# A change to a kernel

A Trainium2 kernel in raw Bass. Each change is traced through the code before it is run; then its result is given, and at the end why.

## The inputs

From the reference program:

~~~python
D_MODEL = 1024
BATCH = 1
SEQ = 1024
DEPTH = 1
N_MEM = 256
MLA_HEADS = 8
MLA_NOPE = 64
MLA_ROPE = 32
MLA_V = 64
MLA_Q_RANK = 256
MLA_KV_RANK = 128
MLA_WIDTH = MLA_HEADS * MLA_V
RET_HEADS = 4
RET_DK = 128
RET_DV = 128
RET_CHUNK = 128
RET_WIDTH = RET_HEADS * RET_DV
X_HEADS = 4
X_HEAD_DIM = D_MODEL // X_HEADS
D_FF = 2816
CONV_W = 3
Q_BLOCK = 128
ROPE_THETA = 10000.0
EPS = 1e-6
IN_WIDTH = MLA_Q_RANK + MLA_KV_RANK + MLA_ROPE + 2 * RET_HEADS * RET_DK + 2 * RET_WIDTH + 2 * D_MODEL
kernel_name = "hybrid_mla_retention_gated_block"
_drawn_inputs = setup_inputs
def setup_inputs(seed: int = 0) -> dict:
    key = jax.random.key(seed)
    ks = jax.random.split(key, 32)
    f32 = jnp.float32
    L = DEPTH
    def w(k, shape, fan_in):
        return jax.random.normal(k, shape, f32) * (fan_in ** -0.5)
    def gain(k, shape):
        return 1.0 + 0.05 * jax.random.normal(k, shape, f32)
    x = jax.random.normal(ks[0], (BATCH, SEQ, D_MODEL), f32)
    mem = jax.random.normal(ks[1], (BATCH, N_MEM, D_MODEL), f32)
    positions = jnp.broadcast_to(jnp.arange(SEQ, dtype=jnp.int32)[None, :], (BATCH, SEQ))
    return {
        "x": x,
        "mem": mem,
        "positions": positions,
        "g_mix": gain(ks[2], (L, D_MODEL)),
        "w_in": w(ks[3], (L, D_MODEL, IN_WIDTH), D_MODEL),
        "b_gate": 0.01 * jax.random.normal(ks[4], (L, 2 * D_MODEL), f32),
        "g_q_lat": gain(ks[5], (L, MLA_Q_RANK)),
        "w_uq": w(ks[6], (L, MLA_Q_RANK, MLA_HEADS * (MLA_NOPE + MLA_ROPE)), MLA_Q_RANK),
        "g_kv_lat": gain(ks[7], (L, MLA_KV_RANK)),
        "w_ukv": w(ks[8], (L, MLA_KV_RANK, MLA_HEADS * (MLA_NOPE + MLA_V)), MLA_KV_RANK),
        "w_proj_mla": w(ks[9], (L, MLA_WIDTH, D_MODEL), MLA_WIDTH),
        "g_ret": gain(ks[10], (L, RET_WIDTH)),
        "w_proj_ret": w(ks[11], (L, RET_WIDTH, D_MODEL), RET_WIDTH),
        "w_out": w(ks[12], (L, D_MODEL, D_MODEL), D_MODEL),
        "g_cross": gain(ks[13], (L, D_MODEL)),
        "g_mem": gain(ks[14], (L, D_MODEL)),
        "w_xq": w(ks[15], (L, D_MODEL, D_MODEL), D_MODEL),
        "w_xkv": w(ks[16], (L, D_MODEL, 2 * D_MODEL), D_MODEL),
        "w_xo": w(ks[17], (L, D_MODEL, D_MODEL), D_MODEL),
        "g_ffn": gain(ks[18], (L, D_MODEL)),
        "w_up": w(ks[19], (L, D_MODEL, 2 * D_FF), D_MODEL),
        "w_conv": w(ks[20], (L, CONV_W, 2 * D_FF), CONV_W),
        "b_conv": 0.01 * jax.random.normal(ks[21], (L, 2 * D_FF), f32),
        "w_down": w(ks[22], (L, D_FF, D_MODEL), D_FF),
        "g_final": gain(ks[23], (D_MODEL,)),
    }
def setup_inputs(seed=0):
    import zlib
    import numpy as np
    out = dict(_drawn_inputs(seed))
    spreads = {}
    factors = {'b_gate': 8.0,
     'g_q_lat': 8.0,
     'g_kv_lat': 8.0,
     'g_ret': 3.153,
     'g_cross': 8.0,
     'g_mem': 6.977,
     'b_conv': 51.949,
     'g_ffn': 8.0}
    for name, (base, spread) in spreads.items():
        noise = np.random.default_rng([zlib.crc32(name.encode()), seed]).standard_normal(out[name].shape)
        drawn = base * np.exp(spread * noise) if base else spread * noise
        out[name] = __import__('jax').numpy.asarray(drawn.astype(out[name].dtype))
    for name, factor in factors.items():
        out[name] = (out[name] * factor).astype(out[name].dtype)
    return out
~~~

## The kernel

This version passes the check below. Parts that the changes do not touch are left out, as marked.

~~~python
import numpy as np
import concourse.bass as bass
from concourse import mybir
from contextlib import ExitStack
D = 1024
T = 1024
P = 128
H2 = 512
KB = D // P
NT = T // P
CH = H2 // P
NMEM = 256
MB = NMEM // P
RH = 4
RDK = 128
MH = 8
NOPE, ROPE, DV = 64, 32, 64
QK = NOPE + ROPE
QR, KVR = 256, 128
QB = QR // P
XH, XD = 4, 256
FF = 2816
FB = FF // P
# ... lines 24 to 36 left out
SLOTS = 4
RAWS = 2
XR = 4
# ... lines 40 to 46 left out
def starts(sizes):
    at, n = {}, 0
    for name, size in sizes:
# ... lines 50 to 61 stand in the diff
SM0, NSMALL = starts(SMALL)
R64, R16 = RDK // 2, ROPE // 2
NF = R64 + R16
CN0, NCONST = starts((("ident", 128), ("tri", 128), ("mask", 128), ("ones", 128), ("inv", NF), ("xi", RH),
                      ("zeta", RH), ("ginv", RH), ("gC", RH), ("eps", 1)))
def build(nc, x, mem, pos, slabs, small, const, out):
# ... lines 68 to 71 left out
    def place(kb, specs):
        with ExitStack() as st:
            if kb:
                st.enter_context(nc.sbuf_tensor(f"below_{specs[0][0]}", [P, int(kb * 256)], f32))
            return [st.enter_context(nc.sbuf_tensor(n, s, f32r if r else f32)) for n, s, r in specs]
    def at_least(eng, s, v):
        if not (isinstance(v, int) and v <= 0):
            eng.wait_ge(s, v)
    def apart(eng, *of):
        if not all(isinstance(v, int) for v in of):
            eng.nop(nofuse=True)
    with ctx:
# ... lines 84 to 87 left out
        raw = sb("raw", [P, RAWS, 1024])
        wh = sb("wh", [P, SLOTS, 1024], f32r)
        wl = sb("wl", [P, SLOTS, 1024], f32r)
        sm = sb("sm", [P, NSMALL])
        cn = sb("cn", [P, NCONST])
# ... lines 93 to 95 left out
        posi = sb("posi", [P, NT], i32)
# ... lines 97 to 100 left out
        mst = sb("mst", [P, 3, MB])
        amax, aneg, asum, ainv = (sb(n, [P, 2, CH]) for n in ("amax", "aneg", "asum", "ainv"))
        ps = ctx.enter_context(nc.psum_tensor("ps", [P, 8, H2], f32))
        uh, ul = place(0, [("uh", [P, KB, T], 1), ("ul", [P, KB, T], 1)])
        xs, ang, kk, junk = place(64, [("xs", [P, NT, D], 0), ("ang", [P, NT, NF], 0), ("kk", [P, NT, NF], 0),
                                       ("junk", [P, D], 0)])
# ... lines 107 to 122 left out
        vrh, vrl, qrow, qr1, qr2 = place(0, [("vrh", [P, NT, MH * DV], 1), ("vrl", [P, NT, MH * DV], 1),
# ... lines 124 to 130 left out
        (xtile,) = place(64, [("xtile", [P, XR, D], 0)])
# ... lines 132 to 136 left out
        acc, rbc, sq, ach, acl = place(128, [("acc", [P, 2, H2], 0), ("rbc", [P, 2, H2], 0), ("sq", [P, 2, H2], 0),
# ... lines 138 to 148 stand in the diff
        f0h, f0l = place(64, [("f0h", [P, KB, H2], 1), ("f0l", [P, KB, H2], 1)])
        f1h, f1l = place(0, [("f1h", [P, KB, H2], 1), ("f1l", [P, KB, H2], 1)])
        (hs,) = place(148, [("hs", [P, 2, T], 0)])
# ... lines 152 to 158 left out
        ident = cn[:, CN0["ident"]:CN0["ident"] + P]
# ... lines 160 to 162 left out
        def smc(name, i=0):
            return col(sm, SM0[name], i)
        def cnc(name, i=0):
            return col(cn, CN0[name], i)
        def blk(t, i, lo=0, hi=T):
            return t[:, i, lo:hi] if isinstance(i, int) else t[:, ds(i, 1), lo:hi].rearrange("p a n -> p (a n)")
        def half(b):
            return slice(b * H2, (b + 1) * H2)
# ... lines 171 to 176 stand in the diff
        for name in ("ld0 ld1 w_hi w_kv_hi w_ready w_used par done0 done1 free0 free1 "
                     "x_ld0 x_ld1 x_ld2 x_ld3 x_ld4 x_ld5 x_ld6 x_ld7 x_sq x_std x_rs x_row xT_t xT_hi xT_lo "
                     "cst angs sinr sins "
                     "rows_qk rot_t rot t_qk qk_hi qk_lo kr_hi kr_lo rows_v v_hi v_lo s_t s_m s_hi s_lo kv_t r_st gn_rc "
                     "r_hi r_lo y_t gn_st var std yn_done yT_t yg_done y_hi y_lo "
# ... lines 182 to 190 stand in the diff
        d_done, d_free = (S["done0"], S["done1"]), (S["free0"], S["free1"])
# ... lines 192 to 209 stand in the diff
        @block.gpsimd
        def _(pool):
# ... lines 212 to 218 stand in the diff
                pool.wait_ge(S[f"ld{j % RAWS}"], 16 * (SLOTS // RAWS * i + j // RAWS + 1))
                if not isinstance(i, int) or i > 0:
                    pool.wait_ge(S["w_used"], SLOTS * (i - 1) + j + 1)
                apart(pool, i)
                pool.tensor_scalar(wh[:, j, :], raw[:, j % RAWS, :], 1.0, None, ALU.mult).then_inc(S["w_hi"], 1)
# ... lines 224 to 236 stand in the diff
                l = pe.matmul(o, lh, rh, start=start, stop=False)
                if freed:
                    l.then_inc(S["w_used"], freed)
                if extra:
                    extra()
                pe.matmul(o, lh, rl, start=False, stop=False)
                return pe.matmul(o, ll, rh, start=False, stop=stop)
            def wslot(j, k, n=P, at=0, width=None):
                c = k * (width or n) + at
                return wh[:, j, c:c + n], wl[:, j, c:c + n]
            def dense(j, s, u, nk, act, width=P, at=0, m=P, freed=1, first=True, between=(None, None),
                      ready=None):
                if first:
                    pe.wait_ge(S["w_ready"], s + 1)
                for b in range(2):
                    at_least(pe, d_free[b], u)
                    for k in range(nk):
                        if ready:
                            ready(k, b)
                        l = mm3(ps[0:m, b, :], *wslot(j, k, m, at, width), *act(k, b), k == 0, k == nk - 1,
                                freed if first and b == k == 0 else 0)
                    l.then_inc(d_done[b], 1)
                    if between[b]:
                        between[b]()
            def dense_late(j, s, u, nk, act, ready):
                pe.wait_ge(S["w_ready"], s + 1)
                for ks in (range(nk - 1), (nk - 1,)):
                    for b in range(2):
# ... lines 265 to 269 left out
                        if nk - 1 in ks:
                            l.then_inc(d_done[b], 1)
# ... lines 272 to 290 stand in the diff
                        l = pe.transpose(ps[:, bank, j * P:(j + 1) * P], zz[:, c:c + P], ident)
                l.then_inc(S["rows_qk"], 1)
            def back_qk(h, u):
                pe.wait_ge(S["rot"], 2 * h + u + 1)
                for bank, rr in ((2, rq), (3, rk)):
                    for j in range(CH):
# ... lines 297 to 303 stand in the diff
                    l = pe.transpose(ps[:, 4, j * P:(j + 1) * P], zv[:, c:c + P], ident)
# ... lines 305 to 338 left out
            def between(h, last=False):
# ... lines 340 to 342 left out
                return (
                    (lambda: (old(back_y, 0), old(back_qk, 1)), lambda: (old(rows_v, 1), old(scores, 1))),
# ... lines 345 to 356 stand in the diff
                for j in range(4):
                    dense(j, SLAB0["ga"] + 4 * i + j, USE0["ga"] + 4 * i + j, KB, of(uh, ul))
            pe.wait_ge(S["y_lo"], 2 * RH)
# ... lines 360 to 489 left out
            for w in range(NW):
# ... lines 491 to 496 left out
                if w and w % CH == 0:
# ... lines 498 to 504 stand in the diff
                    else:
                        pe.wait_ge(d_free[b], USE0["xt"] + t)
# ... lines 507 to 535 left out
            def first_dense(n, s, u, act_):
                def ready(k, b):
# ... lines 538 to 544 left out
            for j in range(1, 4):
                dense(j, SLAB0["xq"] + j, USE0["xq"] + j, KB, halves(g0h, g0l, g1h, g1l))
# ... lines 547 to 586 stand in the diff
                    c = (t % 2) * NMEM
# ... lines 588 to 594 stand in the diff
                at_least(pe, S["xa_l"], v)
                for k in range(MB):
                    for t in range(CH):
# ... lines 598 to 620 stand in the diff
# ... lines 621 to 650 left out
            for t in range(NT):
                for b in range(2):
# ... lines 653 to 655 left out
                    l.then_inc(d_done[b], 1)
# ... lines 657 to 659 left out
# ... lines 660 to 686 stand in the diff
                else:
                    copy((zq, zk, zv)[j][:, half(b)], ps[:, b, :]).then_inc(d_free[b], 1)
            def kr_hi(h, u):
                act.wait_ge(S["rot"], 2 * h + u + 1)
                copy(krh[:, :], rk[:, :]).then_inc(S["kr_hi"], 1)
# ... lines 692 to 848 left out
            for w in range(NW):
# ... lines 850 to 859 left out
# ... lines 860 to 866 stand in the diff
            for t in range(NT):
                for b in range(2):
                    act.wait_ge(d_done[b], USE0["xt"] + t + 1)
                    copy(hT[:, CH * b:CH * (b + 1), t * P:(t + 1) * P],
# ... lines 871 to 877 stand in the diff
                        act.dma_start(mrb[:, m, :], s_mr[m]).then_inc(S[f"mr_ld{m}"], 16)
            for m in range(KB):
                for b in range(2):
                    act.wait_ge(S["mix_m"], 2 * m + b + 1)
                    copy(mih[:, m, half(b)], sab[:, m % 2, half(b)]).then_inc(S["mix_hi"], 1)
                if m + 2 < KB:
# ... lines 884 to 890 stand in the diff
                    act.wait_ge(S["o_ac"], 2 * KB * n + 2 * m + b - 1)
                apart(act, m)
                act.activation(sq_[:, b, :], blk(h_, m, b * H2, (b + 1) * H2), ACT.Square).then_inc(S["o_sq"], 1)
                if gh is not None and b == 0:
                    copy(blk(gh, m, 0, H2), blk(h_, m, 0, H2), scale=smc(gname, m)).then_inc(S["o_gh"], 1)
# ... lines 896 to 898 left out
            def rms(n):
                act.wait_ge(S["ss_t"], n + 1)
                act.activation(rsm[:, :, :], ps[:, 2, 0:2 * NT].rearrange("p (t c) -> p t c", c=2), ACT.Sqrt,
                               scale=1.0 / D, bias=cnc("eps")).then_inc(S["ss_s"], 1)
# ... lines 903 to 913 left out
            act.wait_ge(d_done[1], USE0["out"] + KB)
            for m in range(KB):
                copy(g1h[:, m, :], hT[:, m, H2:T], scale=smc("g_cross", m)).then_inc(S["g1_h"], 1)
# ... lines 917 to 970 stand in the diff
                for t in range(CH):
                    bank = 2 + t // 2 if v % 2 == 0 else 4 + t // 2
                    c = (t % 2) * NMEM
                    l = act.activation(pr[:, v % 2, t, :], ps[:, bank, c:c + NMEM], ACT.Exp, scale=XD ** -0.5,
                                       bias=aneg[:, v % 2, t:t + 1], accum_out=asum[:, v % 2, t:t + 1])
                l.then_inc(S["xa_e"], 1)
            def xa_hi(v):
                act.wait_ge(S["xa_t"], v + 1)
                copy(xph[:, v % 2, :], ps[:, 6:8, :].rearrange("p a n -> p (a n)")).then_inc(S["xa_h"], 1)
            def xo_hi(v):
                j, u = divmod(v, 2)
                for b in range(2):
# ... lines 983 to 997 stand in the diff
                    square(1, m, b, USE0["xo"], hF, sq, f0h, "g_ffn")
                if m + 2 < KB:
                    act.dma_start(hs[:, m % 2, :], s_h[m + 2]).then_inc(S[f"hs_ld{m % 2}"], 16)
            acc_hi(1, acc, ach)
            act.wait_ge(d_done[1], USE0["xo"] + KB)
# ... lines 1003 to 1053 left out
        def _(dve):
            def lo(o, full, h_):
                return dve.tensor_tensor(o, full, h_.bitcast(f32), ALU.subtract)
            def stt(o, a, s_, b_, op0, op1):
                return dve.scalar_tensor_tensor(out=o, in0=a, scalar=s_, in1=b_, op0=op0, op1=op1)
            dve.wait_ge(S["par"], 48)
# ... lines 1060 to 1066 stand in the diff
                dve.wait_ge(S["x_rs"], b + 1)
# ... lines 1068 to 1078 stand in the diff
                ins.then_inc(S["angs"], 1)
# ... lines 1080 to 1153 left out
            def norm_y(h, u):
# ... lines 1155 to 1167 left out
                for j in range(CH):
                    l = dve.tensor_scalar(yn[:, j * P:(j + 1) * P], ps[:, 6, j * P:(j + 1) * P], mvv[:, j, 0:1],
                                          rsd[:, 1, j:j + 1], ALU.subtract, ALU.mult)
                l.then_inc(S["yn_done"], 1)
# ... lines 1172 to 1178 stand in the diff
                dve.wait_ge(S["y_hi"], w + 1)
                lo(blk(ytl, h, u * H2, (u + 1) * H2), t1[:, :], blk(yth, h, u * H2, (u + 1) * H2)).then_inc(
# ... lines 1181 to 1351 left out
                    dve.tensor_tensor(a_, a_, mrb[:, m % 2, half(b)], ALU.add).then_inc(S["mix_m"], 1)
# ... lines 1353 to 1392 left out
            def xq_block(m):
                for b in range(2):
                    dve.wait_ge(d_done[b], USE0["xq"] + m + 1)
                    dve.tensor_tensor(xf[:, b, :], ps[:, b, :], rbc[:, b, :], ALU.mult).then_inc(
                        d_free[b], 1)
# ... lines 1398 to 1429 stand in the diff
                at_least(dve, S["xa_e"], v - 1)
# ... lines 1431 to 1449 left out
            def xo_lo(v):
                j, u = divmod(v, 2)
                for b in range(2):
                    dve.wait_ge(S["xo_h"], 2 * v + b + 1)
# ... lines 1454 to 1460 stand in the diff
                    xa_max(v + 1)
# ... lines 1462 to 1533 left out
def weight_slabs(w_in, w_uq, w_ukv, w_proj_mla, w_proj_ret, w_out, w_xq, w_xkv, w_xo, w_up, w_down):
    out = np.zeros((NSLAB, P, 1024), np.float32)
    n = 0
    def put(w):
        nonlocal n
        k, m = w.shape
        out[n, :, :k // P * m] = w.reshape(k // P, P, m).transpose(1, 0, 2).reshape(P, -1)
# ... lines 1541 to 1546 stand in the diff
    for m in range(KB):
# ... lines 1548 to 1555 left out
    kv = w_ukv.reshape(KVR, MH, NOPE + DV)
    put(kv[:, :, :NOPE].reshape(KVR, -1))
# ... lines 1558 to 1565 stand in the diff
        for c in range(c0, c0 + g):
# ... lines 1567 to 1590 left out
    small = {"g_mix": a(g_mix)[0], "g_cross": a(g_cross)[0], "g_ffn": a(g_ffn)[0], "g_final": a(g_final),
             "g_mem": a(g_mem)[0], "b_gate": a(b_gate)[0], "g_q_lat": a(g_q_lat)[0], "g_kv_lat": a(g_kv_lat)[0],
             "g_ret": a(g_ret)[0], "cw0": w_conv[0], "cw1": w_conv[1], "cw2": w_conv[2], "b_conv": a(b_conv)[0]}
# ... lines 1594 to 1607 left out
~~~

## The check

Each version is built for the chip and then run in the instruction-level simulator with its race detector on. The run must end, and the outputs must be finite and agree with the reference within bounds. A version can fail by a data race, a semaphore race, a deadlock, NaN or inf, wrong values, a read of memory that it has not written, or a refusal by the build. The simulator fills memory that was never written with NaN and refuses most reads of bytes that still belong to an earlier tile.

## Change 1, to the kernel above

~~~diff
--- before.py
+++ after.py
@@ -50,12 +50,12 @@
         at[name] = n
         n += size
     return at, n
-SLAB0, FF_SLAB0 = starts((("ret", 4 * RH), ("ga", KB), ("gr", 2 * KB), ("lat", 4), ("mla", 4), ("mix", KB // 2),
-                          ("out", KB), ("xq", KB), ("xkv", 2 * KB), ("xo", KB)))
+SLAB0, FF_SLAB0 = starts((("xkv", 2 * KB), ("ret", 4 * RH), ("ga", KB), ("gr", 2 * KB), ("lat", 4), ("mla", 4), ("mix", KB // 2),
+                          ("out", KB), ("xq", KB), ("xo", KB)))
 NSLAB = FF_SLAB0 + sum(2 * g + KB for g in FGROUPS)
 assert NSLAB % SLOTS == 0 and all(v % SLOTS == 0 for v in SLAB0.values())
-USE0, FF_USE0 = starts((("ret", 4 * RH), ("ga", KB), ("gr", 2 * KB), ("lat", 4), ("qrow", NT), ("vrow", NT // 2),
-                        ("xt", NT), ("mix", KB), ("out", KB), ("xq", KB), ("xkv", KB), ("xa", 2 * XH), ("xo", KB)))
+USE0, FF_USE0 = starts((("xk", KB // 2), ("xv", 1), ("ret", 4 * RH), ("ga", KB), ("gr", 2 * KB), ("lat", 4), ("qrow", NT), ("vrow", NT // 2),
+                        ("xt", NT), ("mix", KB), ("out", KB), ("xq", KB), ("xa", 2 * XH), ("xo", KB)))
 FIN_USE0 = FF_USE0 + sum(2 * g + KB for g in FGROUPS)
 SMALL = (("g_mix", 8), ("g_cross", 8), ("g_ffn", 8), ("g_final", 8), ("g_mem", 8), ("b_gate", 16), ("g_q_lat", 2),
          ("g_kv_lat", 1), ("g_ret", 4), ("cw0", 44), ("cw1", 44), ("cw2", 44), ("b_conv", 44))
@@ -138,11 +138,14 @@
                                              ("ach", [P, 2, H2], 1), ("acl", [P, 2, H2], 1)])
         (xqh,) = place(0, [("xqh", [P, KB, T], 1)])
         (xql,) = place(96, [("xql", [P, KB, T], 1)])
-        xf, mrow = place(148, [("xf", [P, 2, H2], 0), ("mrow", [P, MB, D], 0)])
-        mkh, mkl, mvh, mvl = place(32, [("mkh", [P, KB, NMEM], 1), ("mkl", [P, KB, NMEM], 1),
-                                        ("mvh", [P, MB, D], 1), ("mvl", [P, MB, D], 1)])
-        mth, mtl, vT = place(64, [("mth", [P, KB, NMEM], 1), ("mtl", [P, KB, NMEM], 1),
-                                  ("vT", [P, 2, NMEM], 0)])
+        (xf,) = place(148, [("xf", [P, 2, H2], 0)])
+        (mrow,) = place(0, [("mrow", [P, MB, D], 0)])
+        mth, mtl, mkh, mkl, mvh, mvl = place(105.5, [
+            ("mth", [P, KB, NMEM], 1), ("mtl", [P, KB, NMEM], 1), ("mkh", [P, KB, NMEM], 1),
+            ("mkl", [P, KB, NMEM], 1), ("mvh", [P, MB, D], 1), ("mvl", [P, MB, D], 1)])
+        (kj0,) = place(128, [("kj0", [P, 2, 2, NMEM], 1)])
+        kj1, vj0, vj1 = place(136, [("kj1", [P, 2, 2, NMEM], 1), ("vj0", [P, 2, MB, XD], 1),
+                                    ("vj1", [P, 2, MB, XD], 1)])
         pr, xph, xpl = place(64, [("pr", [P, 2, CH, NMEM], 0), ("xph", [P, 2, MB * H2], 1),
                                   ("xpl", [P, 2, MB * H2], 1)])
         (hF,) = place(32, [("hF", [P, KB, T], 0)])
@@ -171,6 +174,8 @@
         s_ga = nc.dram_tensor("s_ga", (KB, P, T), f32, kind="Internal").ap()
         s_mr = nc.dram_tensor("s_mr", (KB, P, T), f32, kind="Internal").ap()
         s_h = nc.dram_tensor("s_h", (KB, P, T), f32, kind="Internal").ap()
+        s_k = nc.dram_tensor("s_k", (2, P, KB, NMEM), f32, kind="Internal").ap()
+        s_v = nc.dram_tensor("s_v", (2, P, MB, D), f32, kind="Internal").ap()
         def row(t, i):
             return t[i] if isinstance(i, int) else t[ds(i, 1)].rearrange("a p n -> (a p) n")
         S = {}
@@ -182,9 +187,9 @@
                      "g_st0 g_st1 m_st0 m_st1 "
                      "l_e l_ss l_std l_rc l_c l_hi l_lo k_row k_r1 k_r2 k_T k_hi k_lo "
                      "q_r1 q_rope v_evh o_hi o_lo aux_t aux_hi aux_lo m_s m_mx m_neg m_exp m_ptt m_pth m_ptl "
-                     "m_pv m_ri xt_ld0 xt_ld1 xt_ld2 xt_ld3 sa_ld0 sa_ld1 mr_ld0 mr_ld1 mix_m mix_hi mix_lo "
+                     "m_pv m_ri sa_ld0 sa_ld1 mr_ld0 mr_ld1 mix_m mix_hi mix_lo "
                      "o_gh o_gl o_sq o_ac o_z ac_h ac_l ss_t ss_s rb_r rb_t rb_c g1_h g1_l h_sp "
-                     "xq_h xq_l mm_ld mm_sq mm_st mm_rc mm_n mm_t mm_hi mm_lo kv_h vT_t mv_h mv_l "
+                     "xq_h xq_l mm_ld mm_sq mm_st mm_rc mm_n mm_t mm_hi mm_lo kv_h v_done mv_h mv_l kv_sp kv_ld0 kv_ld1 "
                      "xa_s xa_m xa_n xa_e xa_r xa_p xa_t xa_h xa_l xo_h hs_ld0 hs_ld1 "
                      "c_y0 c_y c_s c_g c_hi c_lo c_zp o_y out_st0 out_st1").split():
             S[name] = sem(name)
@@ -192,18 +197,20 @@
         block = ctx.enter_context(nc.Block())
         @block.sync
         def _(sp):
-            for t in range(NT):
+            for r in range(MB):
+                sp.dma_start(mrow[:, r, :], mem[r * P:(r + 1) * P, :]).then_inc(S["mm_ld"], 16)
+            sp.dma_start(cn[:, :], const).then_inc(S["par"], 16)
+            sp.dma_start(sm[:, :], small).then_inc(S["par"], 16)
+            sp.dma_start(posi[:, :], pos).then_inc(S["par"], 16)
+            for j in range(RAWS):
+                sp.dma_start(raw[:, j, :], slabs[j]).then_inc(S[f"ld{j}"], 16)
+            for t in range(2):
                 sp.dma_start(xs[:, t, :], x[t * P:(t + 1) * P, :]).then_inc(S[f"x_ld{t}"], 16)
-                if t == CH - 1:
-                    sp.dma_start(cn[:, :], const).then_inc(S["par"], 16)
-                    sp.dma_start(sm[:, :], small).then_inc(S["par"], 16)
-                    sp.dma_start(posi[:, :], pos).then_inc(S["par"], 16)
-                    for j in range(RAWS):
-                        sp.dma_start(raw[:, j, :], slabs[j]).then_inc(S[f"ld{j}"], 16)
-            for j in range(RAWS, SLOTS):
+            for j in range(RAWS, 2 * SLOTS):
                 sp.wait_ge(S["w_ready"], j - RAWS + 1)
                 sp.dma_start(raw[:, j % RAWS, :], slabs[j]).then_inc(S[f"ld{j % RAWS}"], 16)
-            with sp.Fori(1, NSLAB // SLOTS) as i:
+                sp.dma_start(xs[:, j, :], x[j * P:(j + 1) * P, :]).then_inc(S[f"x_ld{j}"], 16)
+            with sp.Fori(2, NSLAB // SLOTS) as i:
                 for j in range(SLOTS):
                     sp.wait_ge(S["w_ready"], SLOTS * i + (j - RAWS + 1))
                     sp.dma_start(raw[:, j % RAWS, :], row(slabs, SLOTS * i + j)).then_inc(S[f"ld{j % RAWS}"], 16)
@@ -212,7 +219,7 @@
             def split(i, j, made=0, both=True):
                 s = SLOTS * i + j
                 if not both:
-                    pool.wait_ge(S["w_kv_hi"], s - SLAB0["xkv"] + 1)
+                    pool.wait_ge(S["w_kv_hi"], s + 1)
                     pool.tensor_tensor(wl[:, j, :], raw[:, j % RAWS, :], wh[:, j, :].bitcast(f32),
                                        ALU.subtract).then_inc(S["w_ready"], 1)
                     return
@@ -224,13 +231,11 @@
                 pool.wait_ge(S["w_hi"], s - made + 1)
                 pool.tensor_tensor(wl[:, j, :], raw[:, j % RAWS, :], wh[:, j, :].bitcast(f32),
                                    ALU.subtract).then_inc(S["w_ready"], 1)
-            for j in range(SLOTS):
-                split(0, j)
-            kv, xo = SLAB0["xkv"] // SLOTS, SLAB0["xo"] // SLOTS
-            for a, b, made, both in ((1, kv, 0, True), (kv, xo, 0, False), (xo, NSLAB // SLOTS, 2 * KB, True)):
-                with pool.Fori(a, b) as i:
-                    for j in range(SLOTS):
-                        split(i, j, made, both)
+            for s in range(SLAB0["ret"]):
+                split(s // SLOTS, s % SLOTS, 0, False)
+            with pool.Fori(SLAB0["ret"] // SLOTS, NSLAB // SLOTS) as i:
+                for j in range(SLOTS):
+                    split(i, j, SLAB0["ret"])
         @block.tensor
         def _(pe):
             def mm3(o, lh, ll, rh, rl, start, stop, freed=0, extra=None):
@@ -272,19 +277,58 @@
             def of(h, l):
                 return lambda k, b: (h[:, k, half(b)], l[:, k, half(b)])
             pe.wait_ge(S["par"], 48)
-            for n in range(2 * KB):
+            pe.wait_ge(S["mm_n"], MB)
+            for n in range(KB // 2):
+                for k in range(2):
+                    for r in range(MB):
+                        l = pe.transpose(ps[:, 4 + n, (2 * k + r) * P:(2 * k + r + 1) * P],
+                                         mrow[:, r, (2 * n + k) * P:(2 * n + k + 1) * P], ident)
+                l.then_inc(S["mm_t"], 1)
+            def key_block(m):
+                b = m % 2
+                pe.wait_ge(S["w_ready"], m + 1)
+                at_least(pe, d_free[b], m // 2)
+                for k in range(KB):
+                    if m == 0:
+                        pe.wait_ge(S["mm_lo"], k + 1)
+                    l = mm3(ps[:, b, 0:NMEM], *wslot(m % SLOTS, k), mth[:, k, :], mtl[:, k, :], k == 0, k == KB - 1,
+                            freed=int(k == 0 and m > 0))
+                l.then_inc(d_done[b], 1)
+            def value_rows(c, i):
+                pe.wait_ge(S["w_ready"], KB + SLOTS * c + i + 1)
+                if c == 1 and i == 0:
+                    for b in range(2):
+                        pe.wait_ge(d_free[b], USE0["xv"])
+                for r in range(MB):
+                    for k in range(2):
+                        rows = slice(r * P, (r + 1) * P)
+                        l = mm3(ps[:, r if c else 2 + r, :], mth[:, 2 * i + k, rows], mtl[:, 2 * i + k, rows],
+                                *wslot(i, k, H2), i == k == 0, i == SLOTS - 1 and k == 1, freed=int(r == k == 0))
+                    if i == SLOTS - 1:
+                        l.then_inc(d_done[r] if c else S["v_done"], 1)
+            def turn_x(n):
                 b, k = n // KB, n % KB
                 if k == 0:
                     pe.wait_ge(S["x_row"], CH * (b + 1))
-                if n >= 6:
-                    pe.wait_ge(S["xT_lo"], n - 5)
+                if n < 4:
+                    pe.wait_ge(S["mm_lo"], 2 * n + 2)
+                else:
+                    pe.wait_ge(S["xT_lo"], n - 3)
                 for j in range(CH):
-                    l = pe.transpose(ps[:, 2 + n % 6, j * P:(j + 1) * P], xs[:, CH * b + j, k * P:(k + 1) * P], ident)
+                    l = pe.transpose(ps[:, 4 + n % 4, j * P:(j + 1) * P], xs[:, CH * b + j, k * P:(k + 1) * P], ident)
                 l.then_inc(S["xT_t"], 1)
+            for m in range(KB):
+                key_block(m)
+            for i in range(2 * SLOTS):
+                value_rows(i // SLOTS, i % SLOTS)
+                turn_x(2 * i)
+                turn_x(2 * i + 1)
             def rows_qk(h, u):
                 w = 2 * h + u
-                pe.wait_ge(d_free[u], 4 * h + 2)
+                pe.wait_ge(d_free[u], USE0["ret"] + 4 * h + 2)
                 at_least(pe, S["qk_lo"], w)
+                if isinstance(h, int) and w == 0:
+                    pe.wait_ge(S["mv_l"], MB)
                 for bank, zz in ((2, zq), (3, zk)):
                     for j in range(CH):
                         c = u * H2 + j * P
@@ -297,7 +341,7 @@
                         l = pe.transpose(ps[:, bank, j * P:(j + 1) * P], rr[:, j * P:(j + 1) * P], ident)
                 l.then_inc(S["t_qk"], 1)
             def rows_v(h, u):
-                pe.wait_ge(d_free[u], 4 * h + 3)
+                pe.wait_ge(d_free[u], USE0["ret"] + 4 * h + 3)
                 at_least(pe, S["r_st"], (CH + 1) * (2 * h + u))
                 for j in range(CH):
                     c = u * H2 + j * P
@@ -345,12 +389,14 @@
                     (lambda: old(states, 1), lambda: (old(outs, 1), new(rows_qk, 0))),
                     (lambda: (old(back_y, 1), new(back_qk, 0)), lambda: (new(rows_v, 0), new(scores, 0))),
                     (lambda: (new(states, 0), new(rows_qk, 1)), lambda: new(outs, 0)))
-            pe.wait_ge(S["xT_lo"], 2 * KB)
+            def u_ready(k, b):
+                pe.wait_ge(S["xT_lo"], KB * b + k + 1)
             for j, pair in enumerate(between(0)):
-                dense(j, j, j, KB, of(uh, ul), between=pair, freed=int(j > 0))
+                dense(j, SLAB0["ret"] + j, USE0["ret"] + j, KB, of(uh, ul), between=pair,
+                      ready=(None if j else u_ready))
             with pe.Fori(1, RH) as h:
                 for j, pair in enumerate(between(h)):
-                    dense(j, 4 * h + j, 4 * h + j, KB, of(uh, ul), between=pair)
+                    dense(j, SLAB0["ret"] + 4 * h + j, USE0["ret"] + 4 * h + j, KB, of(uh, ul), between=pair)
             for j, pair in enumerate(between(RH, last=True)):
                 dense(j, SLAB0["ga"] + j, USE0["ga"] + j, KB, of(uh, ul), between=pair)
             with pe.Fori(1, KB // 4) as i:
@@ -498,7 +544,7 @@
                     m_pv(w // CH - 1)
             m_pv(2 * MH - 1)
             for t in range(NT):
-                pe.wait_ge(S[f"xt_ld{t % XR}"], 16 * (t // XR + 1))
+                pe.wait_ge(S[f"x_ld{t % XR}"], 16 * (t // XR + 2))
                 for b in range(2):
                     if t == 0:
                         pe.wait_ge(S["aux_lo"], len(BANK0))
@@ -547,40 +593,10 @@
             with pe.Fori(1, KB // 4) as i:
                 for j in range(4):
                     dense(j, SLAB0["xq"] + 4 * i + j, USE0["xq"] + 4 * i + j, KB, halves(g0h, g0l, g1h, g1l))
-            pe.wait_ge(S["mm_n"], MB)
-            for n in range(KB // 2):
-                for k in range(2):
-                    for r in range(MB):
-                        l = pe.transpose(ps[:, 4 + n, (2 * k + r) * P:(2 * k + r + 1) * P],
-                                         mrow[:, r, (2 * n + k) * P:(2 * n + k + 1) * P], ident)
-                l.then_inc(S["mm_t"], 1)
-            pe.wait_ge(S["mm_lo"], KB)
-            def mem_out(i, j, base):
-                s = SLAB0["xkv"] + base + 4 * i + j
-                b = j % 2
-                pe.wait_ge(S["w_ready"], s + 1)
-                pe.wait_ge(d_free[b], USE0["xkv"] + base // 2 + 2 * i + j // 2)
-                for k in range(KB):
-                    l = mm3(ps[:, b, 0:NMEM], *wslot(j, k), mth[:, k, :], mtl[:, k, :], k == 0, k == KB - 1,
-                            freed=int(k == 0))
-                l.then_inc(d_done[b], 1)
-            with pe.Fori(0, 2) as i:
-                for j in range(4):
-                    mem_out(i, j, 0)
-            def value_rows(m, b):
-                pe.wait_ge(d_free[b], USE0["xkv"] + (KB + m) // 2 + 1)
-                at_least(pe, S["mv_l"], m)
-                for r in range(MB):
-                    l = pe.transpose(ps[:, 4, r * P:(r + 1) * P], vT[:, b, r * P:(r + 1) * P], ident)
-                l.then_inc(S["vT_t"], 1)
-            for i in range(2):
-                for j in range(4):
-                    mem_out(i, j, KB)
-                    m = 4 * i + j
-                    if m:
-                        value_rows(m - 1, (m - 1) % 2)
             def xa_s(v):
                 j, b = divmod(v, 2)
+                kj = kj1 if j % 2 else kj0
+                pe.wait_ge(S[f"kv_ld{j % 2}"], 48 * (j // 2 + 1))
                 at_least(pe, S["xa_e"], v - 1)
                 for t in range(CH):
                     bank = 2 + t // 2 if v % 2 == 0 else 4 + t // 2
@@ -588,7 +604,7 @@
                     q = slice(b * H2 + t * P, b * H2 + (t + 1) * P)
                     for k in range(2):
                         l = mm3(ps[:, bank, c:c + NMEM], xqh[:, 2 * j + k, q], xql[:, 2 * j + k, q],
-                                mkh[:, 2 * j + k, :], mkl[:, 2 * j + k, :], k == 0, k == 1)
+                                kj[:, 0, k, :], kj[:, 1, k, :], k == 0, k == 1)
                 l.then_inc(S["xa_s"], 1)
             def xa_t(v):
                 pe.wait_ge(S["xa_p"], v + 1)
@@ -598,23 +614,17 @@
                         l = pe.transpose(ps[:, 6 + k, t * P:(t + 1) * P], pr[:, v % 2, t, k * P:(k + 1) * P], ident)
                 l.then_inc(S["xa_t"], 1)
             def xa_pv(v):
-                j = v // 2
+                vj = vj1 if v // 2 % 2 else vj0
                 pe.wait_ge(S["xa_l"], v + 1)
-                if v == 0:
-                    pe.wait_ge(S["mv_l"], KB)
                 for b in range(2):
                     pe.wait_ge(d_free[b], USE0["xa"] + v)
                     for k in range(MB):
-                        c = slice(j * XD + b * P, j * XD + (b + 1) * P)
-                        l = mm3(ps[:, b, :], mvh[:, k, c], mvl[:, k, c], xph[:, v % 2, k * H2:(k + 1) * H2],
+                        c = slice(b * P, (b + 1) * P)
+                        l = mm3(ps[:, b, :], vj[:, 0, k, c], vj[:, 1, k, c], xph[:, v % 2, k * H2:(k + 1) * H2],
                                 xpl[:, v % 2, k * H2:(k + 1) * H2], k == 0, k == MB - 1)
                     l.then_inc(d_done[b], 1)
             pe.wait_ge(S["xq_l"], 2 * KB)
-            for b in range(2):
-                pe.wait_ge(d_free[b], USE0["xkv"] + KB)
             xa_s(0)
-            value_rows(KB - 1, (KB - 1) % 2)
-            pe.wait_ge(S["mv_l"], KB)
             for v in range(2 * XH):
                 if v + 1 < 2 * XH:
                     xa_s(v + 1)
@@ -660,27 +670,79 @@
         def _(act):
             def copy(o, i, **kw):
                 return act.activation(o, i, ACT.Copy, **kw)
-            for t in range(NT):
+            for r in range(MB):
+                act.wait_ge(S["mm_ld"], 16 * MB)
+                at_least(act, S["mm_sq"], r)
+                act.activation(junk[:, :], mrow[:, r, :], ACT.Square, accum_out=mst[:, 0, r:r + 1]).then_inc(
+                    S["mm_sq"], 1)
+            act.wait_ge(S["mm_sq"], MB)
+            act.wait_ge(S["par"], 48)
+            act.activation(mst[:, 1, :], mst[:, 0, :], ACT.Sqrt, scale=1.0 / D, bias=cnc("eps")).then_inc(S["mm_st"], 1)
+            def slab_hi(s):
+                act.wait_ge(S[f"ld{s % RAWS}"], 16 * (s // RAWS + 1))
+                at_least(act, S["w_used"], s - SLOTS + 1)
+                copy(wh[:, s % SLOTS, :], raw[:, s % RAWS, :]).then_inc(S["w_kv_hi"], 1)
+            def x_square(t):
                 act.wait_ge(S[f"x_ld{t}"], 16)
+                act.wait_ge(S["mm_sq"], MB)
                 at_least(act, S["x_sq"], t)
                 act.activation(junk[:, :], xs[:, t, :], ACT.Square, accum_out=ssq[:, t:t + 1]).then_inc(S["x_sq"], 1)
                 if t % CH == CH - 1:
                     b = t // CH
                     act.wait_ge(S["x_sq"], t + 1)
-                    if b == 0:
-                        act.wait_ge(S["par"], 48)
                     act.activation(rst_x[:, CH * b:CH * (b + 1)], ssq[:, CH * b:CH * (b + 1)], ACT.Sqrt,
                                    scale=1.0 / D, bias=cnc("eps")).then_inc(S["x_std"], 1)
-            for n in range(2 * KB):
+            def x_hi(n):
                 b, k = n // KB, n % KB
                 act.wait_ge(S["xT_t"], n + 1)
-                copy(uh[:, k, half(b)], ps[:, 2 + n % 6, :], scale=smc("g_mix", k)).then_inc(S["xT_hi"], 1)
+                if n == 0:
+                    act.wait_ge(S["mm_t"], KB // 2)
+                copy(uh[:, k, half(b)], ps[:, 4 + n % 4, :], scale=smc("g_mix", k)).then_inc(S["xT_hi"], 1)
+            def value_hi(c, r):
+                if c:
+                    act.wait_ge(d_done[r], USE0["xv"] + 1)
+                else:
+                    act.wait_ge(S["v_done"], r + 1)
+                copy(mvh[:, r, half(c)], ps[:, r if c else 2 + r, :]).then_inc(S["mv_h"], 1)
+            for s in range(RAWS):
+                slab_hi(s)
+            for k in range(KB):
+                act.wait_ge(S["mm_t"], k // 2 + 1)
+                c = (k % 2) * NMEM
+                copy(mth[:, k, :], ps[:, 4 + k // 2, c:c + NMEM], scale=smc("g_mem", k)).then_inc(S["mm_hi"], 1)
+            for m in range(KB):
+                slab_hi(m + RAWS)
+                if m >= 2:
+                    x_square(m - 2)
+                act.wait_ge(d_done[m % 2], m // 2 + 1)
+                copy(mkh[:, m, :], ps[:, m % 2, 0:NMEM]).then_inc(S["kv_h"], 1)
+            x_square(KB - 2)
+            x_square(KB - 1)
+            for i in range(2 * SLOTS):
+                if KB + RAWS + i < 2 * KB:
+                    slab_hi(KB + RAWS + i)
+                x_hi(2 * i)
+                x_hi(2 * i + 1)
+                if i == SLOTS:
+                    for r in range(MB):
+                        value_hi(0, r)
+                if i == SLOTS + 1:
+                    for b in range(2):
+                        act.wait_ge(d_free[b], USE0["xv"])
+                    act.dma_start(s_k[0], mkh[:, :, :].bitcast(f32)).then_inc(S["kv_sp"], 16)
+                    act.dma_start(s_k[1], mkl[:, :, :].bitcast(f32)).then_inc(S["kv_sp"], 16)
+            for r in range(MB):
+                value_hi(1, r)
             act.wait_ge(S["angs"], 9)
             act.activation(sinT[:, :, :], ang[:, :, :], ACT.Sin).then_inc(S["sins"], 1)
             act.activation(cosT[:, :, :], kk[:, :, :], ACT.Sin).then_inc(S["sins"], 1)
             act.wait_ge(S["sins"], 2)
+            act.wait_ge(S["mv_l"], 2 * MB)
+            act.dma_start(s_v[0], mvh[:, :, :].bitcast(f32)).then_inc(S["kv_sp"], 16)
+            act.dma_start(s_v[1], mvl[:, :, :].bitcast(f32)).then_inc(S["kv_sp"], 16)
+            act.wait_ge(S["kv_sp"], 64)
             def evac(h, j, b):
-                act.wait_ge(d_done[b], 4 * h + j + 1)
+                act.wait_ge(d_done[b], USE0["ret"] + 4 * h + j + 1)
                 if j == 3:
                     at_least(act, S["yg_done"], 2 * h + b - 1)
                     act.activation(sg[:, half(b)], ps[:, b, :], ACT.Silu).then_inc(d_free[b], 1)
@@ -860,7 +922,7 @@
                 if h == MH - 1 and r >= 6:
                     o_hi(2, r - 6)
             for t in range(XR):
-                act.dma_start(xtile[:, t, :], x[t * P:(t + 1) * P, :]).then_inc(S[f"xt_ld{t}"], 16)
+                act.dma_start(xtile[:, t, :], x[t * P:(t + 1) * P, :]).then_inc(S[f"x_ld{t}"], 16)
             m_sum(2 * MH - 1)
             for b in range(2):
                 o_hi(3, b)
@@ -871,7 +933,7 @@
                          ps[:, b, :].rearrange("p (a n) -> p a n", a=CH)).then_inc(d_free[b], 1)
                 if t + XR < NT:
                     act.dma_start(xtile[:, t % XR, :], x[(t + XR) * P:(t + XR + 1) * P, :]).then_inc(
-                        S[f"xt_ld{t % XR}"], 16)
+                        S[f"x_ld{t % XR}"], 16)
                 if t == 0:
                     for m in range(2):
                         act.dma_start(sab[:, m, :], s_ga[m]).then_inc(S[f"sa_ld{m}"], 16)
@@ -884,7 +946,6 @@
                     act.wait_ge(S["mix_lo"], 2 * m + 2)
                     act.dma_start(sab[:, m % 2, :], s_ga[m + 2]).then_inc(S[f"sa_ld{m % 2}"], 16)
                     act.dma_start(mrb[:, m % 2, :], s_mr[m + 2]).then_inc(S[f"mr_ld{m % 2}"], 16)
-            act.dma_start(mrow[:, :, :], mem.rearrange("(r p) n -> p r n", p=P)).then_inc(S["mm_ld"], 16)
             def square(n, m, b, u, h_, sq_, gh=None, gname=None):
                 act.wait_ge(d_free[b], u + m + 1)
                 if not isinstance(m, int) or m > 0 or n > 0:
@@ -917,54 +978,22 @@
             rms(0)
             rms_copy(0, rbc)
             act.wait_ge(S["h_sp"], 16 * KB)
-            def slab_hi(n, j):
-                s = SLAB0["xkv"] + n + j
-                act.wait_ge(S[f"ld{j % RAWS}"], 16 // RAWS * (s - j % RAWS) + 16)
-                act.wait_ge(S["w_used"], s - SLOTS + 1)
-                copy(wh[:, j % SLOTS, :], raw[:, j % RAWS, :]).then_inc(S["w_kv_hi"], 1)
+            def head_kv(j):
+                k, v = (kj1, vj1) if j % 2 else (kj0, vj0)
+                act.dma_start(k[:, :, :, :].bitcast(f32), s_k[:, :, 2 * j:2 * j + 2, :].rearrange("l p c n -> p l c n")).then_inc(
+                    S[f"kv_ld{j % 2}"], 16)
+                act.dma_start(v[:, 0, :, :].bitcast(f32), s_v[0, :, :, j * XD:(j + 1) * XD]).then_inc(S[f"kv_ld{j % 2}"], 16)
+                act.dma_start(v[:, 1, :, :].bitcast(f32), s_v[1, :, :, j * XD:(j + 1) * XD]).then_inc(S[f"kv_ld{j % 2}"], 16)
+            act.wait_ge(S["rb_c"], 1)
+            for j in range(2):
+                head_kv(j)
             def xq_block(m):
                 for b in range(2):
                     act.wait_ge(d_free[b], USE0["xq"] + m + 1)
                     apart(act, m)
                     copy(blk(xqh, m, b * H2, (b + 1) * H2), xf[:, b, :]).then_inc(S["xq_h"], 1)
-            with act.Fori(0, KB - SLOTS) as m:
+            with act.Fori(0, KB) as m:
                 xq_block(m)
-            act.wait_ge(S["mm_ld"], 16)
-            for r in range(MB):
-                at_least(act, S["mm_sq"], r)
-                act.activation(sq[:, :, :].rearrange("p a n -> p (a n)"), mrow[:, r, :], ACT.Square,
-                               accum_out=mst[:, 0, r:r + 1]).then_inc(S["mm_sq"], 1)
-            act.wait_ge(S["mm_sq"], MB)
-            act.activation(mst[:, 1, :], mst[:, 0, :], ACT.Sqrt, scale=1.0 / D, bias=cnc("eps")).then_inc(S["mm_st"], 1)
-            for j in range(SLOTS):
-                xq_block(KB - SLOTS + j)
-                if j < SLOTS - 1:
-                    slab_hi(0, j)
-            for k in range(KB):
-                act.wait_ge(S["mm_t"], k // 2 + 1)
-                c = (k % 2) * NMEM
-                copy(mth[:, k, :], ps[:, 4 + k // 2, c:c + NMEM], scale=smc("g_mem", k)).then_inc(S["mm_hi"], 1)
-            slab_hi(0, SLOTS - 1)
-            with act.Fori(0, KB // SLOTS) as i:
-                for j in range(SLOTS):
-                    b = j % 2
-                    act.wait_ge(d_done[b], USE0["xkv"] + 2 * i + j // 2 + 1)
-                    apart(act, i)
-                    copy(blk(mkh, SLOTS * i + j, 0, NMEM), ps[:, b, 0:NMEM]).then_inc(S["kv_h"], 1)
-                    slab_hi(SLOTS * (i + 1), j)
-            def v_turned(m):
-                act.wait_ge(S["vT_t"], m + 1)
-                copy(mvh[:, :, m * P:(m + 1) * P],
-                     ps[:, 4, 0:NMEM].rearrange("p (r n) -> p r n", r=MB)).then_inc(S["mv_h"], 1)
-            for m in range(KB):
-                b = m % 2
-                act.wait_ge(d_done[b], USE0["xkv"] + KB // 2 + m // 2 + 1)
-                at_least(act, S["vT_t"], m - 1)
-                copy(vT[:, b, :], ps[:, b, 0:NMEM]).then_inc(d_free[b], 1)
-                if m < SLOTS:
-                    slab_hi(KB + SLOTS, m)
-                if m:
-                    v_turned(m - 1)
             def xa_exp(v):
                 act.wait_ge(S["xa_n"], v + 1)
                 at_least(act, S["xa_t"], v - 1)
@@ -983,15 +1012,17 @@
                     act.wait_ge(d_done[b], USE0["xa"] + v + 1)
                     copy(xqh[:, 2 * j + b, half(u)], ps[:, b, :]).then_inc(S["xo_h"], 1)
             xa_exp(0)
-            v_turned(KB - 1)
-            for m in range(2):
-                act.dma_start(hs[:, m, :], s_h[m]).then_inc(S[f"hs_ld{m}"], 16)
             for v in range(2 * XH):
                 xa_hi(v)
                 if v + 1 < 2 * XH:
                     xa_exp(v + 1)
                 if v:
                     xo_hi(v - 1)
+                if v in (2, 4):
+                    head_kv(v // 2 + 1)
+                if v == 0:
+                    for m in range(2):
+                        act.dma_start(hs[:, m, :], s_h[m]).then_inc(S[f"hs_ld{m}"], 16)
             xo_hi(2 * XH - 1)
             for m in range(KB):
                 for b in range(2):
@@ -1060,7 +1091,18 @@
             for o, n in ((ones_r, "ones"), (ident_r, "ident"), (mask_r, "mask")):
                 dve.tensor_copy(o[:, :], cn[:, CN0[n]:CN0[n] + P]).then_inc(S["cst"], 1)
             dve.tensor_copy(posf[:, :], posi[:, :]).then_inc(S["cst"], 1)
-            for b in range(2):
+            dve.wait_ge(S["mm_st"], 1)
+            dve.reciprocal(mst[:, 2, :], mst[:, 1, :]).then_inc(S["mm_rc"], 1)
+            dve.wait_ge(S["mm_rc"], 1)
+            for r in range(MB):
+                dve.tensor_scalar(mrow[:, r, :], mrow[:, r, :], mst[:, 2, r:r + 1], None, ALU.mult).then_inc(
+                    S["mm_n"], 1)
+            for k in range(KB):
+                dve.wait_ge(S["mm_hi"], 2 * (k // 2) + 2)
+                c = (k % 2) * NMEM
+                stt(mtl[:, k, :], ps[:, 4 + k // 2, c:c + NMEM], smc("g_mem", k), mth[:, k, :].bitcast(f32), ALU.mult,
+                    ALU.subtract).then_inc(S["mm_lo"], 1)
+            def x_rows(b):
                 c = slice(CH * b, CH * (b + 1))
                 dve.wait_ge(S["x_std"], b + 1)
                 dve.reciprocal(rst_x[:, c], rst_x[:, c]).then_inc(S["x_rs"], 1)
@@ -1068,11 +1110,30 @@
                 for t in range(CH * b, CH * (b + 1)):
                     dve.tensor_scalar(xs[:, t, :], xs[:, t, :], rst_x[:, t:t + 1], None, ALU.mult).then_inc(
                         S["x_row"], 1)
-            for n in range(2 * KB):
+            def x_lo(n):
                 b, k = n // KB, n % KB
                 dve.wait_ge(S["xT_hi"], n + 1)
-                stt(ul[:, k, half(b)], ps[:, 2 + n % 6, :], smc("g_mix", k), uh[:, k, half(b)].bitcast(f32), ALU.mult,
+                stt(ul[:, k, half(b)], ps[:, 4 + n % 4, :], smc("g_mix", k), uh[:, k, half(b)].bitcast(f32), ALU.mult,
                     ALU.subtract).then_inc(S["xT_lo"], 1)
+            def value_lo(c, r):
+                dve.wait_ge(S["mv_h"], MB * c + r + 1)
+                lo(mvl[:, r, half(c)], ps[:, r if c else 2 + r, :], mvh[:, r, half(c)]).then_inc(S["mv_l"], 1)
+            for m in range(KB):
+                dve.wait_ge(S["kv_h"], m + 1)
+                l = lo(mkl[:, m, :], ps[:, m % 2, 0:NMEM], mkh[:, m, :])
+                l.then_inc(d_free[m % 2], 1)
+                if m == KB - 2:
+                    x_rows(0)
+            for i in range(2 * SLOTS):
+                x_lo(2 * i)
+                x_lo(2 * i + 1)
+                if i == 1:
+                    x_rows(1)
+                if i == SLOTS:
+                    for r in range(MB):
+                        value_lo(0, r)
+            for r in range(MB):
+                value_lo(1, r)
             step = [0]
             def link(ins):
                 step[0] += 1
@@ -1172,7 +1233,7 @@
             def gate_y(h, u):
                 w = 2 * h + u
                 dve.wait_ge(S["yT_t"], w + 1)
-                dve.wait_ge(d_free[u], 4 * h + 4)
+                dve.wait_ge(d_free[u], USE0["ret"] + 4 * h + 4)
                 at_least(dve, S["y_hi"], w)
                 stt(t1[:, :], ps[:, 7, :], smc("g_ret", h), sg[:, half(u)], ALU.mult, ALU.mult).then_inc(
                     S["yg_done"], 1)
@@ -1398,32 +1459,8 @@
                     dve.wait_ge(S["xq_h"], 2 * m + b + 1)
                     lo(blk(xql, m, b * H2, (b + 1) * H2), xf[:, b, :], blk(xqh, m, b * H2, (b + 1) * H2)).then_inc(
                         S["xq_l"], 1)
-            with dve.Fori(0, KB - SLOTS) as m:
+            with dve.Fori(0, KB) as m:
                 xq_block(m)
-            dve.wait_ge(S["mm_st"], 1)
-            dve.reciprocal(mst[:, 2, :], mst[:, 1, :]).then_inc(S["mm_rc"], 1)
-            dve.wait_ge(S["mm_rc"], 1)
-            for r in range(MB):
-                dve.tensor_scalar(mrow[:, r, :], mrow[:, r, :], mst[:, 2, r:r + 1], None, ALU.mult).then_inc(
-                    S["mm_n"], 1)
-            with dve.Fori(KB - SLOTS, KB) as m:
-                xq_block(m)
-            for k in range(KB):
-                dve.wait_ge(S["mm_hi"], 2 * (k // 2) + 2)
-                c = (k % 2) * NMEM
-                stt(mtl[:, k, :], ps[:, 4 + k // 2, c:c + NMEM], smc("g_mem", k), mth[:, k, :].bitcast(f32), ALU.mult,
-                    ALU.subtract).then_inc(S["mm_lo"], 1)
-            with dve.Fori(0, KB // 2) as i:
-                for b in range(2):
-                    dve.wait_ge(S["kv_h"], 2 * i + b + 1)
-                    lo(blk(mkl, 2 * i + b, 0, NMEM), ps[:, b, 0:NMEM], blk(mkh, 2 * i + b, 0, NMEM)).then_inc(
-                        d_free[b], 1)
-            def v_turned(m):
-                dve.wait_ge(S["mv_h"], m + 1)
-                lo(mvl[:, :, m * P:(m + 1) * P], ps[:, 4, 0:NMEM].rearrange("p (r n) -> p r n", r=MB),
-                   mvh[:, :, m * P:(m + 1) * P]).then_inc(S["mv_l"], 1)
-            for m in range(KB - 1):
-                v_turned(m)
             def xa_max(v):
                 c = 2 if v % 2 == 0 else 4
                 dve.wait_ge(S["xa_s"], v + 1)
@@ -1454,7 +1491,6 @@
                     lo(xql[:, 2 * j + b, half(u)], ps[:, b, :], xqh[:, 2 * j + b, half(u)]).then_inc(
                         d_free[b], 1)
             xa_max(0)
-            v_turned(KB - 1)
             xa_norm(0)
             for v in range(2 * XH):
                 if v + 1 < 2 * XH:
@@ -1541,6 +1577,11 @@
         n += 1
     def cols(w, m, width=P):
         return w[:, m * width:(m + 1) * width]
+    for m in range(KB):
+        put(cols(w_xkv, m))
+    for c in range(2):
+        for i in range(SLOTS):
+            put(w_xkv[2 * i * P:2 * (i + 1) * P, D + c * H2:D + (c + 1) * H2])
     for h in range(RH):
         for c in (C_RQ, C_RK, C_RV, C_RG):
             put(w_in[:, c + h * RDK:c + (h + 1) * RDK])
@@ -1558,8 +1599,8 @@
     put(kv[:, :, NOPE:].reshape(KVR, -1))
     for m in range(KB // 2):
         put(cols(w_proj_mla, m, 2 * P))
-    for w, c in ((w_out, KB), (w_xq, KB), (w_xkv, 2 * KB), (w_xo, KB)):
-        for m in range(c):
+    for w in (w_out, w_xq, w_xo):
+        for m in range(KB):
             put(cols(w, m))
     c0 = 0
     for g in FGROUPS:
~~~

### Trace

1. The hunks, in order.
- Tables: `xkv` slabs move to the front (SLAB0: xkv 0, ret 16). USE0 gains `xk` (4) and `xv` (1), so `ret` starts at 5.
- Placement: `mrow` at 0 KB; `mth..mvl` from 105.5 KB; `kj0` at 128; `kj1`, `vj0`, `vj1` from 136; new DRAM `s_k`, `s_v`.
- Semaphores: `xt_ld*` and `vT_t` go; `v_done`, `kv_sp`, `kv_ld0/1` come.
- sync: `mem` first, then constants, slabs and `x` tiles interleaved; loop starts at 2.
- gpsimd: slabs 0 to 15 take only the low part, then a loop with `made` 16.
- tensor: mem transposes, `key_block`, `value_rows`, `turn_x` on banks 4 to 7; `ret` counts shifted; head K/V read from `kj`/`vj`.
- scalar: mem norm, `slab_hi`, x squares, `value_hi`, spills, `head_kv` reloads.
- vector: the matching low parts; `gate_y` count shifted.
- host: slab order.

2. Slab supply. Does each slab reach its slot after the old one is finished? `slab_hi(s)` waits `ld{s%2}` for 16*(s//2+1) and `w_used` for s-3. PE gives `w_used` nothing for slab 0 (`freed=int(k == 0 and m > 0)`), one for each later `xkv` slab, at its first matmul. So `w_used` = s once slab s has begun, which means slab s-1 is over, because the Trainium skill states matmuls complete in program order. For s=4 the wait is 1: slab 1 begun, slab 0 over. For s=15 the wait is 12: slab 12 begun, slab 11 over. Slab 16 on gpsimd waits `SLOTS * (i - 1) + j + 1` = 13. `w_hi` is waited at s-16+1. All agree.

3. Raw buffer. Sync waits `w_ready` j-1 before loading slab j; slab j-2 has then been read by both users. The loop from i=2 asks for 4*2-1 = 7 for slab 8, the same rule. ScalarE makes slabs 0,1, then 2..9 in the key loop, then 10..15 (`KB + RAWS + i < 2 * KB`). The count is 16.

4. Memory norm. `mrow` is loaded by two DMAs and waited at `16 * MB` = 32. The squares write `junk` with a wait between them; `x_square` waits `mm_sq` 2 before reusing it. DVE scales `mrow` after `mm_st`, PE transposes after `mm_n` 2. `uh` lies on `mrow` from 0 KB; the first write, `x_hi(0)`, waits `mm_t` 4. That closes the overlap.

5. Keys. Block m uses bank m%2 and waits `d_free[b]` at m//2: m=2 waits 1, m=7 waits 3. DVE increments `l.then_inc(d_free[m % 2], 1)` once per block. After eight blocks, `free0` = `free1` = 4 and `done0` = `done1` = 4. ScalarE waits `d_done` at m//2+1, up to 4. Consistent.

6. Values. For c=0 the banks are 2 and 3, signalled on `v_done`; for c=1 they are 0 and 1, signalled on `d_done[r]`, which becomes 5. PE waits `d_free` at `USE0["xv"]` = 4 before the second half; key block 7 has supplied it. `value_hi(1, r)` waits `d_done[r]` at 5. Operands: 128 columns of `mth` stationary, 512 weights moving, `wslot(i, k, H2)` covering 2*512 = 1024, matching the host slab of 256 rows by 512. Accumulation starts once per bank and the turned x goes to banks 4 to 7, so no group in the same bank is disturbed.

7. Turned x. Bank 4+n%4 is reused after `xT_lo` n-3, so n=4 waits 1 and n=15 waits 12. For n<4 the wait is `mm_lo` 2n+2, both reads of bank 4+n. `x_rows(1)` runs at i=1, before n=8 asks for `x_row` 8. The sixteen turns can finish.

8. Next, the first retention dense call: `dense(j, SLAB0["ret"] + j, USE0["ret"] + j, ...)` with j=0, thus u = 5. Inside, `at_least(pe, d_free[b], u)` becomes a real wait, `free0 >= 5`. Who makes the fifth increment? After step 5 the value is 4. The c=1 values are the use counted as `xv`, so their reader should be the releaser. `value_hi` ends `.then_inc(S["mv_h"], 1)`. `value_lo` ends `.then_inc(S["mv_l"], 1)`. Neither names `d_free`.

9. Could another line supply it? On ScalarE everything from the start to `evac` is printed; it has only waits on `d_free` there. The first increments are in `evac`, `copy(...).then_inc(d_free[b], 1)`, behind `act.wait_ge(d_done[b], USE0["ret"] + 4 * h + j + 1)` = 6. `done0` is 5 and reaches 6 only through the dense call that is waiting. On DVE the lines after `value_lo` are partly left out, but they are unchanged. In the earlier kernel `rows_qk` waited `4 * h + 2` and `gate_y` `4 * h + 4`, one release per use, and `evac` supplies those, so the unchanged code holds no spare increment ahead of the first retention output.

10. The cycle: PE waits `free0` 5 with 4 present. ScalarE passes `angs`, `mv_l` 4 and `kv_sp` 64, then waits `done0` 6 with 5 present. DVE finishes `value_lo` and then depends on retention outputs. Gpsimd and sync stop once `w_used` stops moving. Nothing can raise `free0`. This holds on every schedule.

11. Spills: `s_k` DMAs wait `d_free` 4 on both banks, so `mkl` is complete, and `mkh` was read by DVE before that. `s_v` waits `mv_l` 4. `kv_sp` is waited at 4*16 = 64, full. The placement of `sinT`, `cosT` and other early buffers against 105.5 to 153.5 KB is left out; no verdict is drawn from it.

12. Cross-attention, later in the program: `head_kv` issues three DMAs on `kv_ld{j%2}`, waited at 48 and 96. `head_kv(2)` follows `xo_hi(1)`, whose `d_done` wait covers `xa_pv(1)`, so `kj0` and `vj0` are free. `kj0` over `acc`, and `kj1`, `vj0`, `vj1` over `sq`, `ach`, `acl`, are written after `rb_c` 1; `rbc` at 132 to 136 KB is untouched. `hs` at 148 is issued after `xa_hi(0)`, which follows `xq_l` 16, so `xf` is dead. `x_ld` reuse waits 32 and 48. The loads reach f32r tiles through a bitcast to f32, with no cast. The Trainium skill does not say whether a build objects to f32r operands filled that way.

13. Weighing. The supply, bank and overlap checks of the early phase close, and the late phase is not reached. The certain fault is the missing release of the second value half: PE's first retention wait asks for 5 when only 4 can arrive, and ScalarE waits on PE. The forecast is a hang at the first retention dense call; a build objection or an unseen overlap would be the remaining ways to fail sooner.

Verdict before the run: it deadlocks (chance of passing: 3 in 100).

### Result

The version deadlocked.

~~~text
DeadlockException: Deadlock detected!
simulate(): machine quiescent with 17 timeline(s) still parked — deadlock:
  core 0 I-10263: parked on SemWait { wait: SyncWait { sync_type: semaphore, id: 130, ant_name: Some("rows_qk"), wait_mode: sem_ge_imm, wait_value: Some(1), wait_reg: None }, receive_overhead_ns: 11 }
  core 0 I-12862: parked on SemWait { wait: SyncWait { sync_type: semaphore, id: 104, ant_name: Some("w_ready"), wait_mode: sem_ge_reg, wait_value: None, wait_reg: Some("SP_tmp_84") }, receive_overhead_ns: 0 }
  core 0 I-209: parked on SemWait { wait: SyncWait { sync_type: semaphore, id: 105, ant_name: Some("w_used"), wait_mode: sem_ge_reg, wait_value: None, wait_reg: Some("Pool_tmp_206") }, receive_overhead_ns: 8 }
  core 0 I-641: parked on SemWait { wait: SyncWait { sync_type: semaphore, id: 109, ant_name: Some("free0"), wait_mode: sem_ge_imm, wait_value: Some(5), wait_reg: None }, receive_overhead_ns: 12 }
  core 0 I-8360: parked on SemWait { wait: SyncWait { sync_type: semaphore, id: 107, ant_name: Some("done0"), wait_mode: sem_ge_imm, wait_value: Some(6), wait_reg: None }, receive_overhead_ns: 8 }
[cut]
~~~

## Trying a fix

Steps 8 to 10 found this fault: I-641 waits for `free0` at 5 while the key blocks give 4, and I-8360 waits for `done0` at 6. The repair lets the last reader, `value_lo(1, r)`, release bank `r`, and moves the spill's wait to that release.

~~~diff
--- before.py
+++ after.py
@@ -738,5 +738,7 @@
             act.activation(cosT[:, :, :], kk[:, :, :], ACT.Sin).then_inc(S["sins"], 1)
             act.wait_ge(S["sins"], 2)
-            act.wait_ge(S["mv_l"], 2 * MB)
+            act.wait_ge(S["mv_l"], MB)
+            for b in range(2):
+                act.wait_ge(d_free[b], USE0["ret"])
             act.dma_start(s_v[0], mvh[:, :, :].bitcast(f32)).then_inc(S["kv_sp"], 16)
             act.dma_start(s_v[1], mvl[:, :, :].bitcast(f32)).then_inc(S["kv_sp"], 16)
@@ -1118,5 +1120,6 @@
             def value_lo(c, r):
                 dve.wait_ge(S["mv_h"], MB * c + r + 1)
-                lo(mvl[:, r, half(c)], ps[:, r if c else 2 + r, :], mvh[:, r, half(c)]).then_inc(S["mv_l"], 1)
+                lo(mvl[:, r, half(c)], ps[:, r if c else 2 + r, :], mvh[:, r, half(c)]).then_inc(
+                    d_free[r] if c else S["mv_l"], 1)
             for m in range(KB):
                 dve.wait_ge(S["kv_h"], m + 1)
~~~

Each bank's count now reaches 5 after both its readers, and `evac` makes the sixth increment only after PE's wait. ScalarE's earlier wait for 4 precedes the new increments through `mv_h`. The `s_v` spill still follows all four `value_lo` calls, and `rows_qk` needs only `mv_l` at 2. The remaining risk is a second fault in the placements or retention lines left out, which the hang kept from running; the printed counts otherwise agree. Chance of passing: 66 in 100.

The patched version passed the check.

The pass confirms that the missing fifth release stopped the program and that the phases behind it satisfy the check; the patched version was not run on a chip. The patch cures the fault. The `s_v` spill still follows all four low parts. The new `d_free` waits before the spill were not tested apart from the release.

## Why change 1 failed

Every use counted in `USE0` needs one release per bank, made after the last read. The rule comes from the code. Before the change, ScalarE's copy into `vT` ended in `.then_inc(d_free[b], 1)` and released each value block.

A chip would be harmed too: the waits are in the program, and the Trainium skill's page on debugging hangs names unsatisfiable semaphore waits as a cause of hangs (not run).

The trace in hindsight. Step 8 decided it, by asking who makes the fifth increment, and step 10's cycle holds in the message.

Step 9 rested partly on left-out DVE lines, inferring no spare release from the earlier kernel's counts; the result settles that. Step 11 left open the early buffers against 105.5 to 153.5 KB, and step 12 the f32r tiles filled through a bitcast. The patched version passed with those lines unchanged, so neither stops this check; nothing about the chip follows.

To carry over. When a change adds a use of a shared bank to a table of use counts, check that the release semaphore that the next use waits on is incremented for that use after its last read, and recount the totals before the first later wait.
